# A change to a kernel

A Trainium2 kernel in raw Bass. Each change is traced through the code before it is run; then its result is given, and at the end why.

## The inputs

From the reference program:

~~~python
D_MODEL = 1024
BATCH = 1
SEQ = 256
DEPTH = 2
HEAD_DIM = 64
GDN_WIDTH = 3 * D_MODEL // 8
CONV_WIDTH = D_MODEL // 4
FOX_WIDTH = D_MODEL - GDN_WIDTH - CONV_WIDTH
MIX_WIDTH = GDN_WIDTH + CONV_WIDTH + FOX_WIDTH
GDN_HEADS = GDN_WIDTH // HEAD_DIM
FOX_HEADS = FOX_WIDTH // HEAD_DIM
GDN_SHORT_CONV = 4
GDN_CHUNK = 64
CONV_KERNEL = 31
FOX_BLOCK = 128
FFN_DENSE = ((8 * D_MODEL // 3 + 127) // 128) * 128
N_EXPERTS = 8
TOP_K = 2
FFN_EXPERT = 7 * D_MODEL // 2
MOE_BLOCK = 128
N_DENSE = (DEPTH + 1) // 2
N_MOE = DEPTH // 2
DEEPNORM_ALPHA = (2 * DEPTH) ** 0.25
DEEPNORM_BETA = (8 * DEPTH) ** -0.25
LN_EPS = 1e-5
NORM_EPS = 1e-6
IN_SIZES = (GDN_WIDTH, GDN_WIDTH, GDN_WIDTH, GDN_HEADS, GDN_HEADS, GDN_WIDTH,
            2 * CONV_WIDTH,
            FOX_WIDTH, FOX_WIDTH, FOX_WIDTH, FOX_HEADS)
IN_COLS = sum(IN_SIZES)
DEPTH_2 = 1
CHUNK = 64
Q_BLOCK = 128
A_HEADS = 8
A_HEAD_DIM = 64
A_WIDTH = A_HEADS * A_HEAD_DIM
IDX_HEADS = 4
IDX_DIM = 64
TOPK_MAX = 256
def setup_inputs(seed=0):
    out = dict(first_inputs(seed))
    for name, value in second_inputs(seed + 1).items():
        if name != "x":
            out[name + "_2"] = value
    return out
def setup_inputs(seed=0):
    import zlib
    import numpy as np
    out = dict(_drawn_inputs(seed))
    spreads = {}
    factors = {'gdn_norm_w': 3.026,
     'cnv_dw_b': 3.656,
     'cnv_ln_g': 3.473,
     'cnv_ln_b': 7.7,
     'ffn1_norm_2': 4.639,
     'mix_norm_2': 3.427,
     'a_q_gain_2': 8.0,
     'a_k_gain_2': 8.0,
     'ssm_lambda_re_2': 64.0,
     'ssm_lambda_im_2': 27.8,
     'ssm_log_dt_2': 30.232,
     'ssm_b_re_2': 39.816,
     'ssm_b_im_2': 40.448,
     'ssm_c_re_2': 40.36,
     'ssm_c_im_2': 39.4,
     'mem_norm_2': 8.0,
     'm_q_gain_2': 8.0,
     'm_k_gain_2': 8.0,
     'ffn2_norm_2': 7.118,
     'final_norm_2': 7.762,
     'rel_bias_2': 4.414}
    for name, (base, spread) in spreads.items():
        noise = np.random.default_rng([zlib.crc32(name.encode()), seed]).standard_normal(out[name].shape)
        drawn = base * np.exp(spread * noise) if base else spread * noise
        out[name] = jnp.asarray(drawn.astype(out[name].dtype))
    for name, factor in factors.items():
        out[name] = (out[name] * factor).astype(out[name].dtype)
    return out
~~~

## The kernel

This version passes the check below. Parts that the changes do not touch are left out, as marked.

~~~python
from contextlib import ExitStack
import numpy as np
import concourse.bass as bass
from concourse import mybir
F32 = mybir.dt.float32
F32R = mybir.dt.float32r
I32 = mybir.dt.int32
ALU = mybir.AluOpType
ACT = mybir.ActivationFunctionType
AX_X = mybir.AxisListType.X
P = 128
D = 1024
T = 256
TT = T // P
DT = D // P
DEPTH = 2
ALPHA = float((2 * DEPTH) ** 0.25)
LN_EPS, NORM_EPS = 1e-5, 1e-6
HD = 64
GW, CW, XW = 384, 256, 384
H = GW // HD
HP = H // 2
TAPS = 31
CHUNK = 64
FFN = 2816
E, FE = 8, 3584
CAP = P
FC = 256
RING = 6
# ... lines 30 to 39 left out
FFN_CHUNKS, MOE_CHUNKS = FFN // FC, FE // FC
# ... lines 41 to 44 left out
AH, IH, MH = 8, 4, 4
TOPK = 64
NS = 8
# ... lines 48 to 59 left out
R2_LDT, R2_FFN1, R2_MIX, R2_MEM, R2_FFN2, R2_LRE, R2_LIM, R2_D, ROWS2 = 0, 8, 16, 24, 32, 40, 48, 56, 58
TWO_PI = (6.28125, 0.0019350051879882812, 3.0199157663446e-07)
ROUND = 12582912.0
PI_F = 3.1415925
ARENA = 27672
R_GCONV, R_DW, R_DWB, R_MIX, ROWS1 = 0, 36, 98, 100, 108
# ... lines 66 to 70 left out
def shape_constants():
# ... lines 72 to 96 left out
    return {k: np.ascontiguousarray(v, dtype=np.float32) for k, v in t.items()}
def constant_offsets():
    at, out = 0, {}
    for k, v in shape_constants().items():
        out[k] = (at, v.shape[1])
# ... lines 102 to 109 stand in the diff
def stage(name):
    return [names.index(name) for names in ONCE if name in names][0] + 1
class Steps:
    def __init__(self, eng, sem):
        self.eng, self.sem, self.n = eng, sem, 0
    def do(self, ins):
        self.n += 1
        ins.then_inc(self.sem, 1)
    def settle(self):
        self.eng.wait_ge(self.sem, self.n)
class Ring:
# ... lines 121 to 123 left out
        self.before = None
    def slot(self, n):
        return self.data[:, (n + self.shift) % RING, :]
    def load(self, sp, n, dst, src, more=0):
        if n + 1 > RING or not isinstance(more, int):
            sp.wait_ge(self.used, n + 1 - RING + more)
# ... lines 130 to 136 left out
        for d, r in parts:
            sp.dma_start(d, r).then_inc(self.loaded[n % RING], 16)
    def halves(self, n):
        return 32 * (n // RING + 1)
    def arrived(self, eng, n, rounds=0):
        eng.wait_ge(self.loaded[n % RING], self.halves(n) + 32 * rounds)
class Gated:
    def __init__(self, sem, kind, ring, hi, lo, first, split_before, chunks, chunks_before, up_banks, y_banks, x, bufs):
        self.ring, self.hi, self.lo, self.n0, self.m0 = ring, hi, lo, first, split_before
# ... lines 146 to 162 left out
def two_block_kernel(nc, a, out):
    CO, CONST_W = constant_offsets()
    with ExitStack() as ctx:
# ... lines 166 to 178 left out
        S = {}
        def sem(name):
            if name not in S:
                S[name] = ctx.enter_context(nc.semaphore(name))
            return S[name]
        bank = [ctx.enter_context(nc.psum_tensor(f"bank{i}", [P, 512], F32)) for i in range(8)]
# ... lines 185 to 192 left out
        consts = sb("consts_sb", [P, CONST_W])
        def const(name, k=0, w=None):
            o, width = CO[name]
            w = w or width
            return consts[:, o + k * w:o + (k + 1) * w]
        ident, ones, half = const("ident"), const("ones"), const("half")
        ring_data = sb("ring_data", [P, RING, 8 * FC])
        ring = Ring(ring_data, [sem(f"loaded{i}") for i in range(RING)], sem("weights_used"), sem("weights_hi"), sem("weights_lo"))
        x = sb("x", [P, TT, D])
        actT = sb("actT", [P, DT, T])
        lnp = sb("lnp", [P, 2, D])
        prow = sb("prow", [P, DEPTH, P])
        pcol = sb("pcol", [P, DEPTH, P])
        hpar = sb("hpar", [P, DEPTH, 24])
        nrmw = sb("nrmw", [P, DEPTH, HD])
        cln = sb("cln", [P, DEPTH, 2, CW])
        router_sb = sb("router_sb", [P, DT, E])
        headg = sb("headg", [P, 4, HD])
        toep = nc.dram_tensor("toep", (AH, P, 512), F32, kind="Internal").ap()
        small = sb("small", [P, 1024])
# ... lines 213 to 272 left out
        yacc = ar(TT, D)
# ... lines 274 to 279 left out
        Ysb = ar(D)
        Pm, PG, PGT = ar(TT, CAP), ar(TT, CAP), ar(TT, P)
# ... lines 282 to 284 left out
        sm = Small()
# ... lines 286 to 288 left out
        bst, mv, std, rstd = sm(TT, 2, 6), sm(TT, 2), sm(TT), sm(TT)
# ... lines 290 to 294 left out
        prow2, pcol2 = prow[:, 0, :], pcol.rearrange("p a b -> p (a b)")
# ... lines 296 to 321 left out
        relb, relb_bc = over(AH), over(AH, P)
        braw, blk = over(2, NS, 16), over(2, NS, 32)
        craw, cd = over(2, 2, HD), over(2, 2, 2, HD)
        btmp = over(2, NS, 16)
# ... lines 326 to 331 left out
        bufs2 = ffn_buffers(2, at_bu + 3 * 8 * FC, cln.rearrange("p a b c -> p (a b c)").rearrange("p (s j c) -> p s j c", s=2, j=TT))
        final_g = qa.rearrange("p j c -> p (j c)")
        xT2_lo = split_parts("xT_lo2", "lnp", 0, DT, T)
        sm = Small(sm.at)
# ... lines 336 to 342 stand in the diff
            v = ap.unsqueeze(axis)
            shape = list(v.shape)
            shape[axis] = n
            return v.broadcast_to(shape)
# ... lines 347 to 364 left out
        ffn = Gated(sem, "ffn", ring, hi1, lo_slots, MIX_LOADS, 0, FFN_CHUNKS, 0, *dense_banks, (xT_hi, xT1_lo), bufs1)
        ffn1 = Gated(sem, "ffn", ring2, hi2, lo_slots, N_FFN1, 0, FFN_CHUNKS, FFN_CHUNKS, *dense_banks, (xT_hi, xT2_lo), bufs2)
        ffn2 = Gated(sem, "ffn", ring2, hi2, lo_slots, N_FFN2, FFN_LOADS, FFN_CHUNKS, 2 * FFN_CHUNKS, *dense_banks, (xT_hi, xT2_lo), bufs2)
        experts = Gated(sem, "moe", ring, hi1, lo_slots, n_moe, FFN_LOADS, MOE_CHUNKS, 0, [[4], [5]], [[6, 7]], (xg_hi, xg_lo), bufs1)
# ... lines 369 to 374 left out
        def _(sp):
            sp.dma_start(x[:, :, :], a["x"][0].rearrange("(j p) d -> p j d", p=P)).then_inc(sem("x_loaded"), 16)
            def mixer(l):
                n0 = (MIX_LOADS + FFN_LOADS) * l
                for m, (c, w, _) in enumerate(PROJ):
                    ring.load(sp, n0 + m, ring.slot(n0 + m)[:, 0:8 * w].rearrange("p (k c) -> p k c", k=DT), cols(a["w_in"][l], c, w))
                for m in range(OUT_LOADS):
                    n = n0 + len(PROJ) + m
                    ring.load(sp, n, ring.slot(n).rearrange("p (k c) -> p k c", k=DT), cols(a["w_out"][l], FC * m, FC))
            def up(f, w1, w3, c, at, r):
                for half in range(2):
                    n = f.n0 + at + half
                    f.ring.load(sp, n, f.ring.slot(n).rearrange("p (k c) -> p k c", k=4),
# ... lines 388 to 391 left out
            def first(f, w1, w3, w2, r=0):
                up(f, w1, w3, 0, 0, r)
# ... lines 394 to 422 left out
            sp.wait_ge(sem("npass_ready"), 1)
# ... lines 424 to 429 left out
            ring2.before = lambda n: sp.wait_ge(ring.used, npass * (E * MOE_LOADS) + (n_moe + n + 1 - RING))
# ... lines 431 to 448 left out
            sp.wait_ge(sem("x_done"), 1)
            sp.dma_start(out[0].rearrange("(j p) d -> p j d", p=P), x[:, :, :]).then_inc(sem("out_stored"), 16)
            sp.wait_ge(sem("out_stored"), 16)
# ... lines 452 to 471 stand in the diff
                if u:
                    pool.wait_ge(sem("ln_done"), u)
                pool.dma_start(lnp[:, 0, :], a[g][u // 2].partition_broadcast(P)).then_inc(sem("lnp_loaded"), 16)
                pool.dma_start(lnp[:, 1, :], a[b][u // 2].partition_broadcast(P)).then_inc(sem("lnp_loaded"), 16)
            def mixer(l):
                pool.wait_ge(sem("logs_ready"), l + 1)
                for j in range(TT):
                    nc.gpsimd.tensor_tensor(four(GM[:, j]), bc(bc(const("gt64"), 1, HP), 1, 2), bc4(gs[:, j, 0:H], P), ALU.mult).then_inc(sem("masked_logs"), 1)
                    nc.gpsimd.tensor_tensor(four(GU[:, j]), bc(bc(const("le64"), 1, HP), 1, 2), bc4(gs[:, j, 0:H], P), ALU.mult).then_inc(sem("masked_logs"), 1)
                for j in range(TT):
                    nc.gpsimd.tensor_tensor(GF[:, j], bc(const("gt256", j, T), 1, H), bc(gs[:, j, H:2 * H], 2, T), ALU.mult).then_inc(sem("masked_forget"), 1)
# ... lines 483 to 485 left out
                for j in range(TT):
                    pool.wait_ge(sem("gdn_act"), 12 * l + 5 + 2 * (j + 1))
                    nc.gpsimd.tensor_tensor(DTm[:, j], DTm[:, j], bc(const("le64"), 1, H), ALU.mult).then_inc(sem("decay_causal"), 1)
                for n in range(LEVELS):
                    for j in range(TT):
# ... lines 491 to 496 left out
                        nc.gpsimd.tensor_tensor(Cl[n % 2][:, j], Lm[:, j], bc(const("lvl", n, P), 1, H), ALU.mult).then_inc(sem("coupling"), 1)
            for l in range(DEPTH):
# ... lines 499 to 504 stand in the diff
                pool.dma_start(prow2[r:r + n, :], a[k][0].rearrange("(t p) -> t p", p=P)).then_inc(ld, 16)
            for r, k in ((R2_LRE, "ssm_lambda_re_2"), (R2_LIM, "ssm_lambda_im_2")):
                pool.dma_start(prow2[r:r + NS, :], a[k][0].rearrange("(j q) p -> j (q p)", q=2)).then_inc(ld, 16)
            pool.dma_start(log_dt[0:NS, :], a["ssm_log_dt_2"][0].rearrange("(j q) -> j q", q=2)).then_inc(sem("dt_loaded"), 16)
            for i, k in enumerate(("a_q_gain_2", "a_k_gain_2", "m_q_gain_2", "m_k_gain_2")):
                pool.dma_start(headg[:, i, :], a[k][0].partition_broadcast(P)).then_inc(ld, 16)
            for i, k in enumerate(("ssm_b_re_2", "ssm_b_im_2")):
                pool.dma_start(braw[:, i], a[k][0].rearrange("(j q) p c -> (q p) j c", q=2)).then_inc(ld, 16)
            for i, k in enumerate(("ssm_c_re_2", "ssm_c_im_2")):
                pool.dma_start(craw[:, i], a[k][0].rearrange("(u g) c p -> (g c) u p", u=2)).then_inc(ld, 16)
# ... lines 515 to 522 stand in the diff
            while n < T:
                c_, s_ = bc(cn, 2, n), bc(sn, 2, n)
                st.settle()
                for dst, x0, x1, op in ((Ct, Ct, St, ALU.subtract), (St, St, Ct, ALU.add)):
                    y0, y1 = (t_[:, 0:NS * n].rearrange("p (j n) -> p j n", j=NS) for t_ in pw)
# ... lines 528 to 532 left out
                st.do(nc.gpsimd.tensor_tensor(t0, cn, sn, ALU.mult))
                st.do(nc.gpsimd.tensor_tensor(t1, sn, sn, ALU.mult))
                st.do(nc.gpsimd.tensor_tensor(q26[4], cn, cn, ALU.mult))
                st.settle()
                st.do(nc.gpsimd.tensor_tensor(cn, q26[4], t1, ALU.subtract))
# ... lines 538 to 544 stand in the diff
                pool.wait_ge(sem("toep_act"), h + 1)
                pool.dma_start(toep[h], tstage[:, h, :]).then_inc(sem("toep_stored"), 16)
            pool.wait_ge(sem("toep_stored"), 16 * AH)
            flat = toep.rearrange("h p c -> (h p c)")
            for j, (o, w) in enumerate(((0, P), (P, T))):
                first = 255 - P * j
# ... lines 551 to 553 left out
            pool.wait_ge(sem("dve_stage"), stage("keys_chosen"))
# ... lines 555 to 557 left out
            pool.dma_start(final_g, a["final_norm_2"][0].partition_broadcast(P)).then_inc(sem("final_gain"), 16)
        @block.tensor
        def _(pe):
# ... lines 561 to 572 left out
                    pe.wait_ge(sem("xT_act"), 2 * plain(u))
                    pe.wait_ge(sem("xT_dve"), 2 * plain(u))
# ... lines 575 to 589 stand in the diff
                        if m - 4 == GLUA_LOAD:
                            pe.wait_ge(sem("glu_ready"), l + 1)
                        else:
                            pe.wait_ge(sem("proj_act"), act_proj(l, m - 4))
                    wt = ring.slot(n0 + m)[:, 0:8 * w].rearrange("p (k c) -> p k c", k=DT)
# ... lines 595 to 599 left out
                    else:
                        for t in range(w // P):
# ... lines 602 to 607 stand in the diff
                    for q, lhs in enumerate((const("le64"), const("gt64"), const("inhalf", 0, P), const("inhalf", 1, P))):
# ... lines 609 to 611 left out
                for m in range(8):
# ... lines 613 to 616 left out
                    mm(bk(4 + (m + 1) % 4, 384), const("gt64") if tr else const("le64"), src, start=True, stop=True).then_inc(sem("gdn_psum"), 1)
# ... lines 618 to 739 left out
                transpose_x(3 * l + 2, x, (sem("ln_done"), 2 * l + 1))
# ... lines 741 to 760 left out
            def down(f, c, r=0):
# ... lines 762 to 765 left out
                for q in range(2):
                    for j in range(f.tiles):
                        t = slice(P * j, P * j + P)
                        for d in range(2):
                            cd = slice(512 * d, 512 * d + 512)
# ... lines 771 to 791 left out
            def moe():
# ... lines 793 to 812 left out
                def scatter(it):
                    pe.wait_ge(sem("ysb_ready"), it * 2 + 2)
                    pe.wait_ge(sem("pgT_ready"), it + 1)
                    pe.wait_ge(sem("moe_zeroed"), it + 1)
                    for j in range(TT):
                        for q in range(2):
                            mm(bank[2 * j + q][:, :], PGT[:, j, :], Ysb[:, 512 * q:512 * q + 512], start=True, stop=True).then_inc(sem("scatter_psum"), 1)
# ... lines 820 to 840 left out
            def prepare():
                pe.wait_ge(sem("params2_loaded"), 16 * 16)
# ... lines 843 to 849 stand in the diff
                    mm(bank[5 + h % 2][:, :], relb_bc[0:32, h, :], const("hot")[0:32, :], start=True, stop=True).then_inc(sem("toep_psum"), 1)
                transpose_x(T_MEM, memx, (sem("rms_done"), 2))
                actT_arrived(T_MEM)
                pe.wait_ge(sem("pcol_ready"), 2)
                for m in range(2):
                    ring2.arrived(pe, N_MEM + m)
                    wt = ring2.slot(N_MEM + m).rearrange("p (k c) -> p k c", k=DT)
                    for j in range(TT):
                        for k in range(DT):
# ... lines 859 to 865 stand in the diff
                        i = nc.tensor.transpose(bk(6, 2, 2, P)[:, g, r], cd[:, r, g].rearrange("p q c -> p (q c)"), ident)
                i.then_inc(sem("pe_stage"), 1)
                pe.wait_ge(sem("dve_stage"), stage("mk_normed"))
# ... lines 869 to 917 left out
                pe.wait_ge(sem("dve_stage"), stage("heads_normed"))
# ... lines 919 to 928 left out
                pe.wait_ge(sem("dve_stage"), stage("states_ready"))
# ... lines 930 to 1002 left out
                pe.wait_ge(sem("act_stage"), stage("ys_ready"))
# ... lines 1004 to 1020 left out
            transpose_x(3, x, (sem("ln_done"), 2))
# ... lines 1022 to 1031 left out
            pe.wait_ge(sem("act_stage"), stage("mkT_act"))
# ... lines 1033 to 1037 left out
        def _(act):
            def a_(o, i, f, inc, **kw):
                nc.scalar.activation(o, i, f, **kw).then_inc(sem(inc), 1)
# ... lines 1041 to 1089 left out
            def norm_std(u):
                act.wait_ge(sem("ln_var"), u + 1)
                a_(std[:, 0:TT], mv[:, :, 1], ACT.Sqrt, "ln_std", bias=LN_EPS)
            def mixer(l):
# ... lines 1094 to 1101 stand in the diff
                    b = m % 4
                    if kind == "tokA":
# ... lines 1104 to 1112 left out
                    elif kind == "fqk":
                        t = (c - C_FQ) // P
                        nq = min(max(3 - t, 0), 2)
                        if nq:
                            a_(fqk[:, t:t + nq, :], bk(b, 2, T)[:, 0:nq], ACT.Copy, "proj_act" if nq == 2 else "act_steps", scale=HD ** -0.5)
                        if nq < 2:
# ... lines 1119 to 1124 stand in the diff
                a_(lg1[:, :, :], lg1[:, :, :], ACT.Ln, "act_gate", bias=1.0)
                a_(beta[:, :, :], tokA[:, :, 6:12], ACT.Sigmoid, "act_gate")
# ... lines 1127 to 1181 left out
            def moe():
# ... lines 1183 to 1192 left out
                def expert(it, is_last):
# ... lines 1194 to 1205 left out
                    act.wait_ge(ring.used, r * 6 + n_moe + MOE_LOADS)
# ... lines 1207 to 1213 left out
            def rms(u, src, ready):
# ... lines 1215 to 1217 left out
                act.wait_ge(sem("rms_sq"), TT * (u + 1))
                a_(r2[:, :], ss2[:, :], ACT.Sqrt, "rms_std", scale=1.0 / D, bias=NORM_EPS)
# ... lines 1220 to 1229 stand in the diff
                    a_(tstage[:, h, :], bank[5 + h % 2][:, :], ACT.Copy, "toep_act")
                act.wait_ge(sem("mem_loaded"), 16)
# ... lines 1232 to 1236 left out
                act.wait_ge(sem("dve_stage"), stage("mk_sumsq"))
                a_(rq[:, 0:TT * MH], ssq[:, 0:TT * MH], ACT.Sqrt, "act_stage", scale=1.0 / HD, bias=NORM_EPS)
                act.wait_ge(sem("pe_stage"), stage("mkT_psum"))
                a_(mkT[:, :, :], bk(4, 2, T), ACT.Copy, "act_stage")
            def branches():
                def project(m):
                    c, w, kind = PROJ2[m]
                    act.wait_ge(ring2.used, N_PROJ2 + m + 1)
# ... lines 1245 to 1251 stand in the diff
                        a_(kiT, bank[b][:, 0:T], ACT.Copy, "act_steps")
                        a_(wi[:, :, :], bank[b][:, T:T + TT * IH].rearrange("p (j h) -> p j h", j=TT), ACT.Copy, "proj2_act", scale=IH ** -0.5)
# ... lines 1254 to 1273 left out
                act.wait_ge(sem("dve_stage"), stage("heads_sumsq"))
# ... lines 1275 to 1305 left out
                act.wait_ge(ring2.used, N_GLU + 1)
                for j in range(TT):
# ... lines 1308 to 1316 stand in the diff
            xT_out(3)
            mixer(1)
# ... lines 1319 to 1327 stand in the diff
            xT_out(T_MIX, gain(R2_MIX))
            branches()
            rms(3, x, (sem("x_mixed"), 1))
            first(ffn2)
# ... lines 1332 to 1335 left out
        def _(dve):
            v = nc.vector
            st = Steps(dve, sem("dve_steps"))
            def xT_out(u, scale=None, actT=actT):
                for b in (1, 3):
# ... lines 1341 to 1343 left out
                    else:
                        st.do(v.tensor_scalar(actT[:, 2 * b, :], bk(b, 2, T)[:, 0], scale(2 * b), None, ALU.mult))
                        v.tensor_scalar(actT[:, 2 * b + 1, :], bk(b, 2, T)[:, 1], scale(2 * b + 1), None, ALU.mult).then_inc(sem("xT_dve"), 1)
# ... lines 1347 to 1389 left out
            def dense(f, u):
# ... lines 1391 to 1399 left out
                dve.wait_ge(f.ring.used, f.n0 + FFN_LOADS)
            def layer_norm(u):
# ... lines 1402 to 1405 left out
                for j in range(TT):
                    i = v.bn_aggr(mv[:, j, :], bst[:, j].rearrange("p a b -> p (a b)"))
                    if j == 0:
                        st.do(i)
                i.then_inc(sem("ln_var"), 1)
# ... lines 1411 to 1425 stand in the diff
                dve.wait_ge(sem("ln_done"), u + 1)
            def mixer(l):
                n0 = (MIX_LOADS + FFN_LOADS) * l
                if l == 0:
# ... lines 1430 to 1432 left out
                    dve.wait_ge(sem("pcol_psum"), 1)
                    v.tensor_copy(pcol[:, :, 0:ROWS1], bk(4, 2, P)[:, :, 0:ROWS1]).then_inc(sem("pcol_ready"), 1)
                    dve.wait_ge(sem("exp_a"), 1)
# ... lines 1436 to 1438 left out
                    dve.wait_ge(sem("pcol_ready"), 1)
# ... lines 1440 to 1454 left out
                for t in range(9):
                    ld = 3 + t // 2
# ... lines 1457 to 1512 left out
                for n in range(LEVELS):
                    for g in range(4):
                        j, hb = g // 2, g % 2
                        hs = slice(3 * hb, 3 * hb + 3)
# ... lines 1517 to 1610 left out
            def moe():
# ... lines 1612 to 1638 left out
                dve.wait_ge(sem("pe_stage"), stage("place_psum"))
# ... lines 1640 to 1645 left out
                st.do(v.tensor_scalar(cnt[:, 2:3], cnt[:, 1:2], float(E), -1.0, ALU.mult, ALU.add))
                st.do(v.tensor_scalar(posx[:, :, 1, :], posx[:, :, 0, :], -1.0 - CAP, None, ALU.add))
# ... lines 1648 to 1659 stand in the diff
                def choose(it):
                    v.tensor_copy(poscol[:, :], posx.rearrange("p j a e -> p j (a e)")[:, :, bass.ds(it, 1)].rearrange("p j o -> p (j o)")).then_inc(sem("pos_ready"), 1)
                    dve.wait_ge(sem("pos_ready"), it + 1)
                    v.tensor_scalar(Pm[:, 0, :], const("iota"), poscol[:, 0:1], None, ALU.is_equal)
                    v.tensor_scalar(Pm[:, 1, :], const("iota"), poscol[:, 1:2], None, ALU.is_equal).then_inc(sem("perm_ready"), 1)
# ... lines 1665 to 1680 left out
                def expert(it, is_last):
# ... lines 1682 to 1696 left out
                    dve.wait_ge(ring.used, r * 6 + n_moe + MOE_LOADS)
                    v.tensor_copy(Ysb[:, 512:1024], bank[7][:, :]).then_inc(sem("ysb_ready"), 1)
                    dve.wait_ge(sem("ysb_ready"), it * 2 + 4)
                    v.memset(bank[6][:, :], 0.0)
# ... lines 1701 to 1706 stand in the diff
                add(last + 1)
# ... lines 1708 to 1733 left out
            def op(ins):
# ... lines 1735 to 1792 stand in the diff
                op(v.tensor_copy(bT[:, :, :, :], bk(5, 2, 2, P)))
# ... lines 1794 to 1797 left out
                v.tensor_reduce(ssq[:, 0:TT * MH].rearrange("p (j h) -> p j h", j=TT), hbuf[:, :, 0:T].rearrange("p j (h d) -> p j h d", d=HD), AX_X, ALU.add).then_inc(sem("dve_stage"), 1)
                dve.wait_ge(sem("act_stage"), stage("mk_std"))
# ... lines 1800 to 1806 left out
                i.then_inc(sem("dve_stage"), 1)
            def branches():
# ... lines 1809 to 1814 left out
                v.tensor_reduce(ssq.rearrange("p (j h) -> p j h", j=TT), hbuf[:, :, 0:832].rearrange("p j (h d) -> p j h d", d=HD), AX_X, ALU.add).then_inc(sem("dve_stage"), 1)
                dve.wait_ge(sem("act_stage"), stage("heads_std"))
# ... lines 1817 to 1829 left out
                i.then_inc(sem("dve_stage"), 1)
                dve.wait_ge(sem("dve_stage"), stage("heads_normed"))
                dve.wait_ge(sem("idx_rel"), IH)
# ... lines 1833 to 1845 left out
                for _ in range(TOPK // 8):
                    for j, c in enumerate(parts):
                        st.do(v.max(max8[:, j, :], work[:, c]))
                    st.settle()
                    for j, c in enumerate(parts):
                        st.do(v.match_replace(out=work[:, c], in_to_replace=max8[:, j, :], in_values=work[:, c], imm_value=-3.0e38))
# ... lines 1852 to 1858 stand in the diff
                        t0, t1, t2 = hbuf[:, 0, 0:T], hbuf[:, 0, T:2 * T], hbuf[:, 0, 2 * T:3 * T]
# ... lines 1860 to 1874 left out
                v.tensor_copy(r2[:, :], r2[:, :]).then_inc(sem("dve_stage"), 1)
                dve.wait_ge(sem("pe_stage"), stage("y_psum"))
                for t in range(2):
                    v.scalar_tensor_tensor(uT[:, t, :], uT[:, t, :], pcol2[:, R2_D + t:R2_D + t + 1], bank[t][:, 0:T], ALU.mult, ALU.add).then_inc(sem("y_read"), 1)
# ... lines 1879 to 1937 left out
            def first(f):
                for at in range(2):
                    low(f, at)
            def fed(f, u):
                dense(f, u)
                for j in range(TT):
                    for q in range(2):
                        xs = x[:, j, 512 * q:512 * q + 512]
                        i = v.scalar_tensor_tensor(xs, bank[2 * j + q][:, :], 0.5, xs, ALU.mult, ALU.add)
                        if 2 * j + q < 3:
# ... lines 1948 to 1955 stand in the diff
            rms(2, x, hbuf)
# ... lines 1957 to 1959 left out
            first(ffn2)
# ... lines 1961 to 1965 left out
            v.tensor_tensor(x[:, :, :], hbuf[:, :, :], bc(final_g, 1, TT), ALU.mult).then_inc(sem("x_done"), 1)
# ... lines 1967 to 1985 left out
~~~

## The check

Each version is built for the chip and then run in the instruction-level simulator with its race detector on. The run must end, and the outputs must be finite and agree with the reference within bounds. A version can fail by a data race, a semaphore race, a deadlock, NaN or inf, wrong values, a read of memory that it has not written, or a refusal by the build. The simulator fills memory that was never written with NaN and refuses most reads of bytes that still belong to an earlier tile. The race detector takes semaphore waits and drains, with what follows from them, as order. Queue order serves between TensorE's matmuls and transposes, except in the row-tile case below; on another engine it does not order a compute instruction's write after an earlier compute instruction's read, whatever the distance. It also counts as data races, when nothing orders them, two engines on one PSUM bank and 32-partition quadrant, reads included; two matmuls from different row tiles of one tiling mode into one bank and quadrant; and two Pool instructions in which different Q7 cores both read or both write the same 16 partitions, the cores being counted from each operand's start partition. A wait on an engine's compute instruction covers its earlier compute instructions. Most reads of SBUF or PSUM bytes last written under another tensor's name are refused, padding included.

## Change 1, to the kernel above

~~~diff
--- before.py
+++ after.py
@@ -102,8 +102,8 @@
         at += v.shape[1]
     return out, at
 ONCE = (
-    ("relb_ready", "angle_reduced", "angles_ready", "blocks_ready", "mk_sumsq", "mk_normed", "heads_sumsq", "heads_normed",
-     "keys_chosen", "states_ready"),
+    ("lambda_inverse", "mk_sumsq", "mk_normed", "heads_sumsq", "heads_normed", "keys_chosen", "states_ready"),
+    ("relb_ready", "angle_reduced", "blocks_ready", "powers_ready"),
     ("dt_ready", "unit_act", "mk_std", "mkT_act", "heads_std", "ys_ready"),
     ("router_psum", "place_psum", "bc_psum", "mkT_psum", "y_psum"),
 )
@@ -336,7 +336,7 @@
         ss2, r2 = sm(TT), sm(TT)
         ssq, rq = sm(TT * 13), sm(TT * 13)
         q26 = [sm(NS) for _ in range(16)]
-        wi, log_dt = sm(TT, IH), sm(2)
+        wi, log_dt, lam2 = sm(TT, IH), sm(2), sm(2, NS)
         max8 = sm(2, 8)
         aneg, asum, arec = sm(AH + MH, TT), sm(AH + MH, TT), sm(AH + MH, TT)
         def bc(ap, axis, n):
@@ -452,20 +452,6 @@
         @block.gpsimd
         def _(pool):
             st = Steps(pool, sem("pool_steps"))
-            ld = sem("params_loaded")
-            pool.dma_start(consts[:, :], a["consts"]).then_inc(sem("consts_loaded"), 16)
-            for l in range(DEPTH):
-                pool.dma_start(prow[R_GCONV:R_GCONV + 36, l, :], a["gdn_conv_w"][l].rearrange("k (t p) -> (k t) p", p=P)).then_inc(ld, 16)
-                pool.dma_start(prow[R_DW:R_DW + 2 * TAPS, l, :], a["cnv_dw_w"][l].rearrange("k (t p) -> (k t) p", p=P)).then_inc(ld, 16)
-                pool.dma_start(prow[R_DWB:R_DWB + 2, l, :], a["cnv_dw_b"][l].rearrange("(t p) -> t p", p=P)).then_inc(ld, 16)
-                pool.dma_start(prow[R_MIX:R_MIX + 8, l, :], a["mix_scale"][l].rearrange("(t p) -> t p", p=P)).then_inc(ld, 16)
-                pool.dma_start(hpar[:, l, 0:6], a["gdn_dt_bias"][l].partition_broadcast(P)).then_inc(ld, 16)
-                pool.dma_start(hpar[:, l, 6:12], a["fox_f_bias"][l].partition_broadcast(P)).then_inc(ld, 16)
-                pool.dma_start(hpar[:, l, 12:18], a["gdn_a_log"][l].partition_broadcast(P)).then_inc(ld, 16)
-                pool.dma_start(nrmw[:, l, :], a["gdn_norm_w"][l].partition_broadcast(P)).then_inc(ld, 16)
-                pool.dma_start(cln[:, l, 0, :], a["cnv_ln_g"][l].partition_broadcast(P)).then_inc(ld, 16)
-                pool.dma_start(cln[:, l, 1, :], a["cnv_ln_b"][l].partition_broadcast(P)).then_inc(ld, 16)
-            pool.dma_start(router_sb[:, :, :], a["moe_router"][0].rearrange("(k p) e -> p k e", p=P)).then_inc(ld, 16)
             pool.wait_ge(sem("consts_loaded"), 16)
             def layer_norm_params(u):
                 g, b = [("ln_mix_g", "ln_mix_b"), ("ln_ffn_g", "ln_ffn_b")][u % 2]
@@ -499,6 +485,55 @@
                 layer_norm_params(2 * l)
                 mixer(l)
                 layer_norm_params(2 * l + 1)
+            def op(ins):
+                st.do(ins)
+                st.settle()
+            def states_parameters():
+                g, tt = nc.gpsimd, nc.gpsimd.tensor_tensor
+                pool.wait_ge(sem("params2_loaded"), 16 * 16)
+                g.tensor_copy(relb_bc[0:32], bc(relb[0:32, :], 2, P)).then_inc(sem("pool_stage"), 1)
+                st.do(g.tensor_scalar(headg[:, 0:3:2, :], headg[:, 0:3:2, :], HD ** -0.5, None, ALU.mult))
+                st.do(g.memset(blk[:, :, :, :], 0.0))
+                lr, li = pcol2[:, R2_LRE:R2_LRE + NS], pcol2[:, R2_LIM:R2_LIM + NS]
+                cn, sn = q26[0], q26[1]
+                pool.wait_ge(sem("pcol_ready"), 2)
+                pool.wait_ge(sem("act_stage"), stage("dt_ready"))
+                st.do(tt(q26[6], lr, q26[5], ALU.mult))
+                op(tt(q26[7], li, q26[5], ALU.mult))
+                op(g.tensor_scalar(q26[9], q26[7], float(1 / (2 * np.pi)), ROUND, ALU.mult, ALU.add))
+                op(g.tensor_scalar(q26[9], q26[9], ROUND, None, ALU.subtract))
+                for part in TWO_PI:
+                    op(g.tensor_scalar(q26[10], q26[9], -part, None, ALU.mult))
+                    op(tt(q26[7], q26[7], q26[10], ALU.add))
+                g.tensor_scalar(q26[10], q26[7], PI_F, -PI_F, ALU.min, ALU.max).then_inc(sem("pool_stage"), 1)
+                pool.wait_ge(sem("act_stage"), stage("unit_act"))
+                op(tt(q26[12], q26[11], q26[11], ALU.mult))
+                op(g.tensor_scalar(cn, q26[12], -2.0, 1.0, ALU.mult, ALU.add))
+                st.do(tt(q26[13], q26[8], cn, ALU.mult))
+                st.do(tt(q26[14], q26[8], sn, ALU.mult))
+                op(g.tensor_scalar(q26[13], q26[13], 1.0, None, ALU.subtract))
+                st.do(tt(q26[5], q26[13], lr, ALU.mult))
+                st.do(tt(q26[6], q26[14], li, ALU.mult))
+                st.do(tt(q26[7], q26[14], lr, ALU.mult))
+                op(tt(q26[9], q26[13], li, ALU.mult))
+                st.do(tt(q26[5], q26[5], q26[6], ALU.add))
+                op(tt(q26[7], q26[7], q26[9], ALU.subtract))
+                pool.wait_ge(sem("dve_stage"), stage("lambda_inverse"))
+                st.do(tt(q26[5], q26[5], q26[15], ALU.mult))
+                op(tt(q26[7], q26[7], q26[15], ALU.mult))
+                fr, fi = bc(q26[5], 2, 16), bc(q26[7], 2, 16)
+                for r, (b0, b1, o) in enumerate(((0, 1, ALU.subtract), (1, 0, ALU.add))):
+                    st.do(tt(btmp[:, 0], fr, braw[:, b0], ALU.mult))
+                    op(tt(btmp[:, 1], fi, braw[:, b1], ALU.mult))
+                    for q in range(2):
+                        hs = slice(HD * q, HD * q + HD)
+                        op(tt(blk[hs, r, :, 16 * q:16 * q + 16], btmp[hs, 0], btmp[hs, 1], o))
+                for r in range(2):
+                    for q in range(2):
+                        i = g.tensor_scalar(cd[:, r, :, q, :], craw[:, r], const("parity")[:, q:q + 1], (1.0, -1.0)[r], ALU.mult, ALU.mult)
+                        if (r, q) != (1, 1):
+                            st.do(i)
+                i.then_inc(sem("pool_stage"), 1)
             pool.wait_ge(sem("ln_done"), 3)
             ld = sem("params2_loaded")
             for r, k, n in ((R2_FFN1, "ffn1_norm_2", 8), (R2_MIX, "mix_norm_2", 8), (R2_MEM, "mem_norm_2", 8), (R2_FFN2, "ffn2_norm_2", 8), (R2_D, "ssm_d_2", 2)):
@@ -515,8 +550,9 @@
             pool.dma_start(relb[0:32, :], a["rel_bias_2"]).then_inc(ld, 16)
             pool.wait_ge(sem("dt_loaded"), 16)
             nc.gpsimd.tensor_copy(prow2[R2_LDT:R2_LDT + NS, :].rearrange("j (q p) -> j q p", q=2), bc(log_dt[0:NS, :], 2, HD)).then_inc(sem("dt_spread"), 1)
+            states_parameters()
             cn, sn, t0, t1 = q26[0], q26[1], q26[2], q26[3]
-            pool.wait_ge(sem("dve_stage"), stage("angles_ready"))
+            pool.wait_ge(sem("ln_done"), 4)
             st.do(nc.gpsimd.memset(Ct[:, :, 0:1], 1.0))
             st.do(nc.gpsimd.memset(St[:, :, 0:1], 0.0))
             n = 1
@@ -538,7 +574,7 @@
                 st.do(nc.gpsimd.tensor_tensor(sn, t0, t0, ALU.add))
                 n *= 2
             st.settle()
-            nc.gpsimd.memset(q26[2][:, :], 0.0).then_inc(sem("powers_ready"), 1)
+            nc.gpsimd.memset(q26[2][:, :], 0.0).then_inc(sem("pool_stage"), 1)
             pool.wait_ge(sem("x_fed"), 1)
             pool.dma_start(memx[:, :, :], a["mem_2"][0].rearrange("(j p) d -> p j d", p=P)).then_inc(sem("mem_loaded"), 16)
             for h in range(AH):
@@ -575,15 +611,9 @@
             def mixer(l):
                 n0 = (MIX_LOADS + FFN_LOADS) * l
                 if l == 0:
-                    pe.wait_ge(sem("consts_loaded"), 16)
+                    pe.wait_ge(sem("ident_loaded"), 16)
                     transpose_x(0, x, (sem("x_loaded"), 16))
-                    pe.wait_ge(sem("params_loaded"), 16 * (10 * DEPTH + 1))
-                    for k in range(DEPTH):
-                        i = nc.tensor.transpose(bank[4][:, P * k:P * k + ROWS1], prow[0:ROWS1, k, :], ident[0:ROWS1, 0:ROWS1])
-                    i.then_inc(sem("pcol_psum"), 1)
                 actT_arrived(3 * l)
-                if l == 0:
-                    pe.wait_ge(sem("pcol_ready"), 1)
                 for m, (c, w, kind) in enumerate(PROJ):
                     ring.arrived(pe, n0 + m)
                     if m >= 4:
@@ -602,6 +632,12 @@
                             for k in range(DT):
                                 i = mm(bk(b, 2, T)[:, t], wt[:, k, P * t:P * t + P], actT[:, k, :], start=k == 0, stop=k == DT - 1)
                     i.then_inc(ring.used, 1)
+                    if l == 0 and m == 1:
+                        pe.wait_ge(sem("consts_loaded"), 16)
+                        pe.wait_ge(sem("params_loaded"), 16 * (10 * DEPTH + 1))
+                        for k in range(DEPTH):
+                            i = nc.tensor.transpose(bank[4][:, P * k:P * k + ROWS1], prow[0:ROWS1, k, :], ident[0:ROWS1, 0:ROWS1])
+                        i.then_inc(sem("pcol_psum"), 1)
                 pe.wait_ge(sem("logs_ready"), l + 1)
                 for j in range(TT):
                     g = gs[:, j, 0:H]
@@ -843,7 +879,7 @@
                 pe.wait_ge(sem("dt_spread"), 1)
                 nc.tensor.transpose(bank[4][:, 0:ROWS2], prow2[0:ROWS2, :], ident[0:ROWS2, 0:ROWS2]).then_inc(sem("pcol_psum"), 1)
             def prepare_more():
-                pe.wait_ge(sem("dve_stage"), stage("relb_ready"))
+                pe.wait_ge(sem("pool_stage"), stage("relb_ready"))
                 for h in range(AH):
                     if h >= 2:
                         pe.wait_ge(sem("toep_act"), h - 1)
@@ -859,7 +895,7 @@
                             i = mm(bk((4, 7)[m], TT, FC)[:, j], memT[:, k, P * j:P * j + P], wt[:, k, :], start=k == 0, stop=k == DT - 1)
                     i.then_inc(ring2.used, 1)
                 pe.wait_ge(sem("toep_act"), AH)
-                pe.wait_ge(sem("dve_stage"), stage("blocks_ready"))
+                pe.wait_ge(sem("pool_stage"), stage("blocks_ready"))
                 for g in range(2):
                     for r in range(2):
                         nc.tensor.transpose(bk(5, 2, 2, P)[:, g, r], blk[:, r, 4 * g:4 * g + 4, :].rearrange("p j c -> p (j c)"), ident)
@@ -1094,8 +1130,6 @@
                 n0 = (MIX_LOADS + FFN_LOADS) * l
                 if l == 0:
                     xT_out(0)
-                    act.wait_ge(sem("params_loaded"), 16 * (10 * DEPTH + 1))
-                    a_(hpar[:, :, 18:24], hpar[:, :, 12:18], ACT.Exp, "exp_a")
                 def project(m):
                     c, w, kind = PROJ[m]
                     act.wait_ge(ring.used, n0 + m + 1)
@@ -1119,6 +1153,9 @@
                             a_(fqk[:, t + nq:t + 2, :], bk(b, 2, T)[:, nq:2], ACT.Copy, "proj_act")
                 for m in range(3):
                     project(m)
+                if l == 0:
+                    act.wait_ge(sem("params_loaded"), 16 * (10 * DEPTH + 1))
+                    a_(hpar[:, :, 18:24], hpar[:, :, 12:18], ACT.Exp, "exp_a")
                 act.wait_ge(sem("gates_abs"), l + 1)
                 a_(lg1[:, :, :], az[:, :, :], ACT.Exp, "act_gate", scale=-1.0)
                 act.wait_ge(sem("act_gate"), 3 * l + 1)
@@ -1220,10 +1257,6 @@
             def prepare():
                 act.wait_ge(sem("pcol_ready"), 2)
                 a_(q26[5][:, :], pcol2[:, R2_LDT:R2_LDT + NS], ACT.Exp, "act_stage")
-                act.wait_ge(sem("dve_stage"), stage("angle_reduced"))
-                a_(q26[8][:, :], q26[6][:, :], ACT.Exp, "act_steps")
-                a_(q26[1][:, :], q26[10][:, :], ACT.Sin, "act_steps")
-                a_(q26[11][:, :], q26[10][:, :], ACT.Sin, "act_stage", scale=0.5)
             def prepare_more():
                 for h in range(AH):
                     act.wait_ge(sem("toep_psum"), h + 1)
@@ -1245,7 +1278,7 @@
                     b = m % 4
                     o = bk(b, TT, w)
                     if m == 0:
-                        act.wait_ge(sem("powers_ready"), 1)
+                        act.wait_ge(sem("pool_stage"), stage("powers_ready"))
                     if kind == "qi":
                         a_(qiT[:, :, :], o, ACT.Copy, "proj2_act")
                     elif kind == "kiw":
@@ -1308,9 +1341,29 @@
                     for q in range(2):
                         a_(gl[:, j, 512 * q:512 * q + 512], bank[2 * j + q][:, :], ACT.Sigmoid, "glu_sig")
                 xT_out(T_MERGED)
+            def unit_factors():
+                act.wait_ge(sem("pool_stage"), stage("angle_reduced"))
+                a_(q26[8][:, :], q26[6][:, :], ACT.Exp, "act_steps")
+                a_(q26[1][:, :], q26[10][:, :], ACT.Sin, "act_steps")
+                a_(q26[11][:, :], q26[10][:, :], ACT.Sin, "act_stage", scale=0.5)
             def first(f):
                 for at in range(2):
                     high(f, at)
+            act.dma_start(consts[:, 0:P], a["consts"][:, 0:P]).then_inc(sem("ident_loaded"), 16)
+            act.dma_start(consts[:, P:], a["consts"][:, P:]).then_inc(sem("consts_loaded"), 16)
+            ld = sem("params_loaded")
+            for l in range(DEPTH):
+                act.dma_start(prow[R_GCONV:R_GCONV + 36, l, :], a["gdn_conv_w"][l].rearrange("k (t p) -> (k t) p", p=P)).then_inc(ld, 16)
+                act.dma_start(prow[R_DW:R_DW + 2 * TAPS, l, :], a["cnv_dw_w"][l].rearrange("k (t p) -> (k t) p", p=P)).then_inc(ld, 16)
+                act.dma_start(prow[R_DWB:R_DWB + 2, l, :], a["cnv_dw_b"][l].rearrange("(t p) -> t p", p=P)).then_inc(ld, 16)
+                act.dma_start(prow[R_MIX:R_MIX + 8, l, :], a["mix_scale"][l].rearrange("(t p) -> t p", p=P)).then_inc(ld, 16)
+                act.dma_start(hpar[:, l, 0:6], a["gdn_dt_bias"][l].partition_broadcast(P)).then_inc(ld, 16)
+                act.dma_start(hpar[:, l, 6:12], a["fox_f_bias"][l].partition_broadcast(P)).then_inc(ld, 16)
+                act.dma_start(hpar[:, l, 12:18], a["gdn_a_log"][l].partition_broadcast(P)).then_inc(ld, 16)
+                act.dma_start(nrmw[:, l, :], a["gdn_norm_w"][l].partition_broadcast(P)).then_inc(ld, 16)
+                act.dma_start(cln[:, l, 0, :], a["cnv_ln_g"][l].partition_broadcast(P)).then_inc(ld, 16)
+                act.dma_start(cln[:, l, 1, :], a["cnv_ln_b"][l].partition_broadcast(P)).then_inc(ld, 16)
+            act.dma_start(router_sb[:, :, :], a["moe_router"][0].rearrange("(k p) e -> p k e", p=P)).then_inc(ld, 16)
             mixer(0)
             dense(ffn)
             norm_std(1)
@@ -1319,9 +1372,10 @@
             moe()
             norm_std(3)
             prepare()
+            first(ffn1)
             rms(0, x, (sem("ln_done"), 4))
-            first(ffn1)
             split_xT(T_FFN1, gain(R2_FFN1))
+            unit_factors()
             dense(ffn1)
             prepare_more()
             rms(2, x, (sem("x_fed"), 1))
@@ -1411,15 +1465,12 @@
                 dve.wait_ge(sem("ln_std"), u + 1)
                 st.do(v.reciprocal(rstd[:, 0:TT], std[:, 0:TT]))
                 st.settle()
-                for j in range(TT):
-                    st.do(v.tensor_scalar(x[:, j, :], x[:, j, :], mv[:, j, 0:1], rstd[:, j:j + 1], ALU.subtract, ALU.mult))
                 dve.wait_ge(sem("lnp_loaded"), 32 * (u + 1))
-                st.settle()
-                for j in range(TT):
-                    st.do(v.tensor_tensor(x[:, j, :], x[:, j, :], lnp[:, 0, :], ALU.mult))
-                st.settle()
-                for j in range(TT):
-                    i = v.tensor_tensor(x[:, j, :], x[:, j, :], lnp[:, 1, :], ALU.add)
+                for j in range(TT):
+                    st.do(v.scalar_tensor_tensor(x[:, j, :], x[:, j, :], mv[:, j, 0:1], lnp[:, 0, :], ALU.subtract, ALU.mult))
+                st.settle()
+                for j in range(TT):
+                    i = v.scalar_tensor_tensor(x[:, j, :], x[:, j, :], rstd[:, j:j + 1], lnp[:, 1, :], ALU.mult, ALU.add)
                     if j == 0:
                         st.do(i)
                 i.then_inc(sem("ln_done"), 1)
@@ -1648,12 +1699,6 @@
                 st.settle()
                 v.tensor_copy(npass_i[:, :], cnt[:, 1:3]).then_inc(sem("npass_ready"), 1)
                 st.do(v.tensor_scalar(posx[:, :, 0, :], posx[:, :, 0, :], -1.0, None, ALU.add))
-                st.do(v.tensor_scalar(yacc[:, :, :], x[:, :, :], ALPHA, None, ALU.mult))
-                v.memset(PGT[:, :, :], 0.0).then_inc(sem("pgT_ready"), 1)
-                v.memset(Ysb[:, 0:512], 0.0).then_inc(sem("ysb_ready"), 1)
-                v.memset(Ysb[:, 512:], 0.0).then_inc(sem("ysb_ready"), 1)
-                v.memset(bank[6][:, :], 0.0)
-                v.memset(bank[7][:, :], 0.0).then_inc(sem("moe_zeroed"), 1)
                 dve.wait_ge(sem("npass_ready"), 1)
                 st.settle()
                 last = dve.value_load(npass_i[0:1, 1:2], min_val=E - 1, max_val=2 * E - 1)
@@ -1701,6 +1746,13 @@
                     v.memset(bank[7][:, :], 0.0).then_inc(sem("moe_zeroed"), 1)
                 choose(0)
                 gathered(0)
+                st.do(v.tensor_scalar(yacc[:, :, :], x[:, :, :], ALPHA, None, ALU.mult))
+                v.memset(PGT[:, :, :], 0.0).then_inc(sem("pgT_ready"), 1)
+                v.memset(Ysb[:, 0:512], 0.0).then_inc(sem("ysb_ready"), 1)
+                v.memset(Ysb[:, 512:], 0.0).then_inc(sem("ysb_ready"), 1)
+                v.memset(bank[6][:, :], 0.0)
+                v.memset(bank[7][:, :], 0.0).then_inc(sem("moe_zeroed"), 1)
+                st.settle()
                 with dve.Fori(0, last) as it:
                     expert(it, False)
                 expert(last, True)
@@ -1735,58 +1787,17 @@
                 st.do(ins)
                 st.settle()
             def prepare():
-                tt = v.tensor_tensor
                 dve.wait_ge(sem("pcol_psum"), 2)
                 v.tensor_copy(pcol2[:, 0:ROWS2], bank[4][:, 0:ROWS2]).then_inc(sem("pcol_ready"), 1)
-                v.tensor_copy(relb_bc[0:32], bc(relb[0:32, :], 2, P)).then_inc(sem("dve_stage"), 1)
-                dve.wait_ge(sem("dve_stage"), stage("relb_ready"))
+            def lambda_inverse():
                 lr, li = pcol2[:, R2_LRE:R2_LRE + NS], pcol2[:, R2_LIM:R2_LIM + NS]
-                cn, sn = q26[0], q26[1]
-                dve.wait_ge(sem("act_stage"), stage("dt_ready"))
-                op(tt(q26[6], lr, q26[5], ALU.mult))
-                op(tt(q26[7], li, q26[5], ALU.mult))
-                op(v.tensor_scalar(q26[9], q26[7], float(1 / (2 * np.pi)), ROUND, ALU.mult, ALU.add))
-                op(v.tensor_scalar(q26[9], q26[9], ROUND, None, ALU.subtract))
-                op(v.scalar_tensor_tensor(q26[10], q26[9], -TWO_PI[0], q26[7], ALU.mult, ALU.add))
-                op(v.scalar_tensor_tensor(q26[10], q26[9], -TWO_PI[1], q26[10], ALU.mult, ALU.add))
-                op(v.scalar_tensor_tensor(q26[10], q26[9], -TWO_PI[2], q26[10], ALU.mult, ALU.add))
-                v.tensor_scalar(q26[10], q26[10], PI_F, -PI_F, ALU.min, ALU.max).then_inc(sem("dve_stage"), 1)
-                op(v.tensor_scalar(headg[:, 0:3:2, :], headg[:, 0:3:2, :], HD ** -0.5, None, ALU.mult))
-                dve.wait_ge(sem("act_stage"), stage("unit_act"))
-                op(tt(q26[12], q26[11], q26[11], ALU.mult))
-                op(v.tensor_scalar(cn, q26[12], -2.0, 1.0, ALU.mult, ALU.add))
-                op(tt(q26[13], q26[8], cn, ALU.mult))
-                v.tensor_tensor(q26[14], q26[8], sn, ALU.mult).then_inc(sem("dve_stage"), 1)
-                dve.wait_ge(sem("dve_stage"), stage("angles_ready"))
-                op(tt(q26[15], lr, lr, ALU.mult))
-                op(tt(q26[5], li, li, ALU.mult))
-                op(tt(q26[15], q26[15], q26[5], ALU.add))
-                op(v.reciprocal(q26[15], q26[15]))
-                op(v.tensor_scalar(q26[13], q26[13], 1.0, None, ALU.subtract))
-                op(tt(q26[5], q26[13], lr, ALU.mult))
-                op(tt(q26[6], q26[14], li, ALU.mult))
-                op(tt(q26[5], q26[5], q26[6], ALU.add))
-                op(tt(q26[5], q26[5], q26[15], ALU.mult))
-                op(tt(q26[7], q26[14], lr, ALU.mult))
-                op(tt(q26[9], q26[13], li, ALU.mult))
-                op(tt(q26[7], q26[7], q26[9], ALU.subtract))
-                op(tt(q26[7], q26[7], q26[15], ALU.mult))
-                fr, fi = bc(q26[5], 2, 16), bc(q26[7], 2, 16)
-                op(v.memset(blk[:, :, :, :], 0.0))
-                for r, (b0, b1, o) in enumerate(((0, 1, ALU.subtract), (1, 0, ALU.add))):
-                    op(tt(btmp[:, 0], fr, braw[:, b0], ALU.mult))
-                    op(tt(btmp[:, 1], fi, braw[:, b1], ALU.mult))
-                    for q in range(2):
-                        hs = slice(HD * q, HD * q + HD)
-                        op(tt(blk[hs, r, :, 16 * q:16 * q + 16], btmp[hs, 0], btmp[hs, 1], o))
-                for r in range(2):
-                    for q in range(2):
-                        i = v.tensor_scalar(cd[:, r, :, q, :], craw[:, r], const("parity")[:, q:q + 1], (1.0, -1.0)[r], ALU.mult, ALU.mult)
-                        if (r, q) != (1, 1):
-                            st.do(i)
-                i.then_inc(sem("dve_stage"), 1)
+                st.do(v.tensor_tensor(lam2[:, 0, :], lr, lr, ALU.mult))
+                op(v.tensor_tensor(lam2[:, 1, :], li, li, ALU.mult))
+                op(v.tensor_tensor(lam2[:, 0, :], lam2[:, 0, :], lam2[:, 1, :], ALU.add))
+                v.reciprocal(q26[15][:, :], lam2[:, 0, :]).then_inc(sem("dve_stage"), 1)
             def prepare_more():
                 tt = v.tensor_tensor
+                dve.wait_ge(sem("pool_stage"), stage("blocks_ready"))
                 rms(1, memx, memx)
                 xT_out(T_MEM, gain(R2_MEM), memT)
                 dve.wait_ge(sem("pe_stage"), stage("bc_psum"))
@@ -1852,7 +1863,7 @@
                     st.settle()
                 v.tensor_scalar(score, work, -2.5e38, NEG, ALU.is_gt, ALU.mult).then_inc(sem("dve_stage"), 1)
                 dve.wait_ge(sem("bu_act"), NS)
-                dve.wait_ge(sem("powers_ready"), 1)
+                dve.wait_ge(sem("pool_stage"), stage("powers_ready"))
                 for sign in (-1, 1):
                     for j in range(NS):
                         c, s, br, bi = Ct[:, j, :], St[:, j, :], bu[:, j, 0, :], bu[:, j, 1, :]
@@ -1948,8 +1959,10 @@
                             st.do(i)
                 i.then_inc(sem("x_fed"), 1)
             prepare()
+            dve.wait_ge(sem("pcol_ready"), 2)
+            lambda_inverse()
+            first(ffn1)
             rms(0, x, hbuf)
-            first(ffn1)
             split_xT(T_FFN1, xT2_lo, gain(R2_FFN1))
             fed(ffn1, 1)
             prepare_more()
~~~

### Trace

1. The diff, in order.
- ONCE: `dve_stage` becomes lambda_inverse, mk_sumsq and so on; a new row gives `pool_stage` relb_ready, angle_reduced, blocks_ready, powers_ready.
- `lam2` (2 x 8 words) is added to the small buffer.
- The start-up DMAs leave Pool.
- Pool gains `op` and `states_parameters` (relb_bc, headg, blk, cd, btmp, q26); the wait before Ct/St becomes `ln_done` 4; powers_ready moves to `pool_stage`.
- PE: `ident_loaded`; the prow transposes into bank 4 move behind projection m == 1, and the PE wait on `pcol_ready` 1 goes.
- PE's relb and blocks waits change semaphore.
- ACT: the `exp_a` activation moves behind project(2); the unit factors move to `unit_factors`; ACT issues the start-up DMAs; `first(ffn1)` goes before `rms(0)`.
- DVE: layer_norm is fused; the MoE zeroing goes behind `choose(0)`/`gathered(0)`; the parameter arithmetic shrinks to `lambda_inverse`; `prepare_more` waits for blocks_ready; `first(ffn1)` goes before `rms(0)`.

2. Do the stage numbers match the increments? Pool raises `pool_stage` at the relb_bc copy (1), the min/max clamp (2), the last cd product (3) and the closing memset of q26[2] (4). DVE raises lambda_inverse as 1, and the remaining names keep their order. ACT raises dt_ready in `prepare` and unit_act in `unit_factors`, still 1 and 2. The counts agree.

3. Start-up. Does anything read consts before it lands? PE waits on `ident_loaded` before transpose_x, which needs the identity. The split at column P takes ident as the first constant; the deciding lines (72 to 96) are left out. PE waits on `consts_loaded` and on `params_loaded` at 16 * 21 before the prow transposes. ACT issues 10 * 2 + 1 = 21 parameter DMAs, so that count is met. DVE waits on `pcol_psum` 1, which carries both arrivals to it. Pool keeps its own `consts_loaded` wait.

4. Does start-up deadlock or collide in PSUM? PE's m = 0 to 3 needs no proj_act, and the transposes at m == 1 need only DMAs. ACT runs project(0..2), then exp_a. DVE waits for pcol_psum and exp_a, then goes on to the gates that ACT awaits. No cycle shows. Bank 4: projections use banks m % 4, so 0 to 3. The next printed PE write to bank 4 follows `logs_ready`, which rests on gate work behind DVE's exp_a wait and so behind its bank 4 copy. That closes.

5. layer_norm: (x - mean) * g, settle, then * rstd + b, equal to the old form. `lnp_loaded` is awaited before the first use of lnp, and rstd was settled. Both operations are VectorE forms with [P,1] scalars. It closes.

6. MoE. Are zeros laid over live data? `scatter(0)` wants ysb_ready 2, pgT_ready 1 and moe_zeroed 1, and all still come from the moved block. `choose` prints only poscol and Pm. The body of `gathered` is left out, as is where PE's first gather sits against scatter(0). Posx is settled before `choose(0)`, and yacc is settled before the loop. Nothing printed fails.

7. Waits around the moved arithmetic. `params2_loaded` counts 5 + 2 + 4 + 2 + 2 + 1 = 16 DMAs, meeting 16 * 16. Pool awaits pcol_ready 2, produced by DVE after the PE transpose, which follows dt_spread, which Pool has already issued. ACT reaches `unit_factors` after split_xT, which does not need Pool's moved arithmetic; DVE awaits blocks_ready only after `fed(ffn1, 1)`. No cycle. ACT's `first(ffn1)` lies behind `prepare`'s wait for pcol_ready 2, and DVE issues that copy after layer_norm(3), so ln_done 4 holds.

8. Early Pool writes to relb_bc and blk now follow only ln_done 3 and the DMAs. Their neighbours relb, braw and craw receive DMA data at that same point in the old code. The layout of `over` is left out, so no overlap can be shown.

9. Pool core partitions. blk[hs] and btmp[hs] with q = 1 start at partition 64, so cores are counted from there. Each of these is an `op`, settled before and after. The btmp[:, 1] product is an `op` too, and its settle covers btmp[:, 0]. No overlap is left between differing cores.

10. Now q26 on Pool, instruction by instruction. `st.do` increments pool_steps without waiting; only `op` or `st.settle()` waits. The q26[6] and q26[7] products: the second is an `op`, both settled. ROUND and the three TWO_PI parts, first to last, are all `op`. After unit_act, q26[12] and cn are `op`. Then comes:
`st.do(tt(q26[13], q26[8], cn, ALU.mult))`
`st.do(tt(q26[14], q26[8], sn, ALU.mult))`
`op(g.tensor_scalar(q26[13], q26[13], 1.0, None, ALU.subtract))`
With steps s+1, s+2 and s+3, the last wait before the third is for s, made by cn's `op`. The third reads and rewrites q26[13], written at s+1. Its own settle for s+3 comes only after it.

11. Does another line order s+1 before s+3? No wait_ge stands among the three, and no drain. The increment of s+1 is awaited only by the wait for s+3. One instruction lies between, but that is distance and not a wait. The Trainium skill's GPSIMD page says completion of a Pool instruction gates what waits on its semaphore and does not hold back the next Pool instruction. Its strongest stale-read case is a different core, and here both start at partition 0, so each core reads its own partitions; silicon may give the right value. The check, however, counts waits and drains as order and, between compute instructions, grants queue order only to TensorE's matmuls and transposes, the row-tile case apart. Here a read and a write of q26[13] follow an earlier write with neither. In the old DVE code q26[13] was an `op`, and its subtraction came after several settled ones.

12. The rest of the chain: q26[5], q26[6], q26[7] and q26[9] are settled by the last `op`; the sum and difference are settled before the wait on lambda_inverse; the products with q26[15] are settled. cd's four products touch disjoint parts. `lambda_inverse` on DVE settles lam2[1], which covers lam2[0], then settles the sum before the reciprocal. Only the triple in step 10 stays open.

13. Weighing. The q26[13] pair is straight-line code met on every schedule, before any output is written. The unseen MoE and overlay lines are only possible faults. The forecast is a data race on q26[13] between two Pool instructions; the remaining doubt is whether the detector accepts a same-core read after a write one instruction apart.

Verdict before the run: it fails with a data race (chance of passing: 21 in 100).

### Result

The version failed with a data race.

~~~text
RaceCondition: Single-core race (core 0)
READ(small) without proper synchronization with prior op WRITE(small) which is Pool instruction #92, but this READ is only synchronized with Pool instructions through #91.
Prior Instruction I-1128 :  PL TensorTensor wait:S[pool_steps]>=14 out=[dt.float32@small_set+827:[[1024, 128], [1, 8]]] in=[dt.float32@small_set+787:[[1024, 128], [1, 8]], dt.float32@small_set+723:[[1024, 128], [1, 8]]] op=AluOpType.mult  update:S[pool_steps]++1
Current Instruction I-1130 :  PL TensorScalarPtr out=[dt.float32@small_set+827:[[1024, 128], [1, 8]]] in=[dt.float32@small_set+827:[[1024, 128], [1, 8]], 1] op0=AluOpType.subtract reverse0=False op1=AluOpType.bypass reverse1=False apply_transpose=False is_tensor_scalar_addr=False is_scalar_tensor_tensor=False is_tensor_tensor_scan=False negate_second_output=False  update:S[pool_steps]++1
~~~

## Trying a fix

Steps 10 and 11 found this fault: column 827 is `q26[13]`, I-1128 the product (Pool #92) and I-1130 the unwaited subtraction, synchronized only through #91. A settle must stand between them; making `q26[14]`'s product an `op` supplies it and covers both products.

~~~diff
--- before.py
+++ after.py
@@ -511,5 +511,5 @@
                 op(g.tensor_scalar(cn, q26[12], -2.0, 1.0, ALU.mult, ALU.add))
                 st.do(tt(q26[13], q26[8], cn, ALU.mult))
-                st.do(tt(q26[14], q26[8], sn, ALU.mult))
+                op(tt(q26[14], q26[8], sn, ALU.mult))
                 op(g.tensor_scalar(q26[13], q26[13], 1.0, None, ALU.subtract))
                 st.do(tt(q26[5], q26[13], lr, ALU.mult))
~~~

With the patch Pool waits for `pool_steps` 16 before the subtraction, so the write at 15 is ordered ahead of the read. `op` still raises the semaphore once, so no later count moves and no new cycle arises. The rest of the Pool chain is settled as printed. The doubt lies in what follows the old stop: the reordered `first(ffn1)` and the left-out layout of the overlays. Chance of passing: 80 in 100.

The patched version passed the check.

The patched version passed, which confirms that the unsettled `q26[13]` pair was the only fault the check finds; it was not run on a chip. The patch cures it with a real wait. "A settle must stand between them" is too strict: any wait that covers the first product, or a drain, would serve. Making the `q26[13]` product an `op` is another place. As patched, the subtraction also waits for the `q26[14]` product, which it does not read.

## Why change 1 failed

The deciding rule is the check's: on Pool a wait or a drain orders a read after a write, and queue order does not. Before the change DVE settled the `q26[13]` product in its own `op`.

Harm on a chip is unclear. Both operands share a start partition, and by the Trainium skill's GPSIMD page each core finishes its share before it starts the next instruction; the stale read measured there concerns a different core. Yet that page counts a write as complete once it has landed in SBUF.

The trace in hindsight. Steps 10 and 11 decided it, and they hold: the write at s+1, the read at s+3, the last wait for s.

Steps 3, 6, 7 and 8 rested partly on left-out lines: the place of the identity in consts, the body of `gathered`, DVE's order before `prepare`, and the layout of `over`. The patched version keeps those lines and passed, which settles these doubts for the simulator only. The doubt in step 13, whether a same-core read one instruction apart is accepted, is settled: it is refused. Step 11's remark that silicon may give the right value was not tested.

To carry over. When a chain moves to an engine other than TensorE and always-settling calls become a mix of `st.do` and `op`, check for every two accesses to the same bytes, at least one of them a write, that a drain, or a wait that orders the second after the first, stands between them; an unrelated instruction between them orders nothing for the check.
